# Hybrid gated-delta and state-space block with gates and retrieval layer

A Trainium2 kernel in Tile, and a series of changes to it. Each change is traced through the code, then its result is given.

The kernel walks `schedule()`: each "in" entry is a 16-k `product` of the split input against streamed weight units, and each "br" entry multiplies finished head outputs into `accg` or `accs[0]`. `Stream` loads raw weights on the sync queue, and ScalarE and VectorE cut each unit into `hi` and `lo`, which TensorE uses in three matmuls per k and token half. The heads (`gdn_gen`, `ssm_gen`), `small_gen` and the convolutions are generators in `Background`. Each k of a product calls `bg.step(1)`, which resumes at most one generator, at the earliest three steps after a plain yield, two after `yield -1`, eight after `yield 5`. Rotating tiles share the slots of their tag, a slot passes on only when the earlier tile's accesses are done, and `small_e[2]`, `zg`, `merged` and `bg.drain` order the generators against the main sequence.

## The inputs

The reference program's inputs, by name, type and shape:

~~~text
x: float32 [1, 256, 2048]
mix_norm_w: float32 [1, 2048]
w_in: float32 [1, 2048, 26720]
gate_b: float32 [1, 2, 2048]
ssm_conv_w: float32 [1, 4, 6144]
ssm_conv_b: float32 [1, 6144]
ssm_dt_bias: float32 [1, 64]
ssm_a_log: float32 [1, 64]
ssm_d: float32 [1, 64]
ssm_norm_w: float32 [1, 4096]
gdn_conv_w: float32 [1, 4, 8192]
gdn_dt_bias: float32 [1, 16]
gdn_a_log: float32 [1, 16]
gdn_norm_w: float32 [1, 256]
w_branch_ssm: float32 [1, 4096, 2048]
w_branch_gdn: float32 [1, 4096, 2048]
w_out: float32 [1, 2048, 2048]
ffn_norm_w: float32 [1, 2048]
peer_w_q: float32 [1, 2048, 2048]
peer_sub_keys: float32 [1, 8, 2, 128, 128]
peer_u: float32 [1, 16384, 2048]
peer_v: float32 [1, 16384, 2048]
final_norm_w: float32 [2048]
~~~

## The kernel

This version passes the check below. Parts that the changes do not touch are left out, as marked.

~~~python
from contextlib import ExitStack
import numpy as np
import concourse.bass as bass
import concourse.tile as tile
from concourse import mybir
F = mybir.dt.float32
FR = mybir.dt.float32r
F16 = mybir.dt.float16
U32 = mybir.dt.uint32
AF = mybir.ActivationFunctionType
OP = mybir.AluOpType
PSUM = bass.MemoryType.PSUM
DRAM = bass.MemoryType.DRAM
D = 2048
T = 256
EPS = 1e-6
NH = 16
NG = 8
GSCALE = 32768.0
SSM_BASE = 0
GDN_BASE = 10304
GATE_BASE = 22624
def in_proj_tiles():
    z, xs, b, c = 0, 4096, 8192, 9216
    dt = 10240
    gq, gk, gv = GDN_BASE, GDN_BASE + 2048, GDN_BASE + 4096
    gz = GDN_BASE + 8192
    bt = GDN_BASE + 12288
    def bc(g):
        return [(b + 128 * g, 128), (c + 128 * g, 128)]
    t = {"small": bc(0) + [(dt, 64), (bt, 16), (bt + 16, 16)]}
    for h in range(NH):
        t["qkv", h] = [(gq + 128 * h, 128), (gk + 128 * h, 128), (gv + 256 * h, 256)]
    for j in range(NH // 2):
        t["gz", j] = [(gz + 512 * j, 512)]
    for g in range(NG):
        t["sx", g] = [(xs + 512 * g, 512)]
        t["sz", g] = [(z + 512 * g, 512)]
    for g in (1, 3, 5):
# ... lines 40 to 43 left out
            t["gate", i, n] = [(GATE_BASE + 2048 * i + 512 * n, 512)]
    return t
def schedule():
    o = [("in", ("gz", 0)), ("in", "small")]
    for j in range(NH // 2):
        o.append(("in", ("qkv", 2 * j)))
        if j > 1:
            o.append(("br", "gdn", j - 2))
        o.append(("in", ("qkv", 2 * j + 1)))
        if j != 6:
            o.append(("in", ("gz", min(j + 1, 7))))
    o += [("in", ("gate", 1, 0)), ("in", ("gate", 1, 1)), ("br", "gdn", NH // 2 - 2),
          ("in", ("gate", 1, 2)), ("br", "gdn", NH // 2 - 1)]
    for g in range(NG):
        if g % 2:
            o.append(("in", ("bc", g)))
        o += [("in", ("sx", g)), ("in", ("sz", g))]
        if g:
            o.append(("br", "ssm", g - 1))
    o += [("in", ("gate", 1, 3)), ("in", ("gate", 0, 0)), ("in", ("gate", 0, 1)),
          ("br", "ssm", NG - 1), ("in", ("gate", 0, 2)), ("in", ("gate", 0, 3))]
    return o
class Stream:
    def __init__(self, tc, nc, ctx, units, raw_bufs, cut_bufs):
        self.nc, self.units = nc, units
        self.pr = ctx.enter_context(tc.tile_pool(name="wraw", bufs=raw_bufs))
        self.pc = ctx.enter_context(tc.tile_pool(name="wcut", bufs=cut_bufs))
        self.raw_bufs, self.ahead = raw_bufs, cut_bufs - 1
        self.raw, self.cut = {}, {}
        self.nl = self.ns = self.nu = 0
    def load(self, upto=10 ** 9):
        while self.nl < min(len(self.units), upto, self.ns + self.raw_bufs):
            ap, n = self.units[self.nl]
            t = self.pr.tile([128, 1024], F, name="raw")
            self.nc.sync.dma_start(t[:, :n], ap)
            self.raw[self.nl] = (t, n)
            self.nl += 1
    def split(self):
        t, n = self.raw.pop(self.ns)
        hi = self.pc.tile([128, 1024], FR, name="whi")
        lo = self.pc.tile([128, 1024], FR, name="wlo")
        self.nc.scalar.activation(hi[:, :n], t[:, :n], AF.Copy)
        self.nc.vector.tensor_tensor(lo[:, :n], t[:, :n], hi[:, :n].bitcast(F), op=OP.subtract)
        self.cut[self.ns] = (hi, lo)
        self.ns += 1
        self.load()
    def next(self):
        u = self.nu
        self.nu += 1
        while self.ns < len(self.units) and self.ns <= u + self.ahead:
            self.split()
        return self.cut.pop(u)
class Background:
    def __init__(self, cool=3):
        self.q, self.clock, self.cool = [], 0, cool
    def add(self, gen):
        e = [gen, -10 ** 9, False]
        self.q.append(e)
        return e
    def _run(self, e):
        try:
            e[1] = self.clock + (next(e[0]) or 0)
            self.q.append(e)
        except StopIteration:
            e[2] = True
    def step(self, n=1):
        self.clock += 1
        for _ in range(n):
            for i, e in enumerate(self.q):
                if self.clock - e[1] >= self.cool:
                    self.q.pop(i)
                    self._run(e)
                    break
    def drain(self, es):
        while not all(e[2] for e in es):
            self.clock += 1
            e = self.q.pop(0)
            self._run(e)
def bc_ap(ap, n, parts=128):
    return bass.AP(tensor=ap.tensor, offset=ap.offset, ap=[[0, parts], [1, n]])
def block(ctx, tc, nc, I, out, dbg=None):
    cp = ctx.enter_context(tc.tile_pool(name="consts", bufs=1))
    T16 = ctx.enter_context(tc.tile_pool(name="act", bufs=4))
    big = ctx.enter_context(tc.tile_pool(name="big", bufs=4, space=PSUM))
    psp = ctx.enter_context(tc.tile_pool(name="psp", bufs=4, space=PSUM))
    dram = ctx.enter_context(tc.tile_pool(name="dram", bufs=1, space=DRAM))
    V, S, G, PE = nc.vector, nc.scalar, nc.gpsimd, nc.tensor
    order = schedule()
    tiles = in_proj_tiles()
    wide = {}
    units = []
    def add_units(name, off, count, n):
        src = I[name]
        for u in range(count):
            units.append((bass.AP(tensor=src.tensor, offset=src.offset + off + u * 128 * n,
                                  ap=[[n, 128], [1, n]]), n))
    off = 0
    for o in order:
        if o[0] == "in":
            w = sum(n for _, n in tiles[o[1]])
            wide[o[1]] = w
            add_units("w_in", off, 8, 2 * w)
            off += D * w
        else:
            add_units("w_" + o[1], o[2] * 512 * D, 8, 1024)
    add_units("w_out", 0, 32, 1024)
# ... lines 150 to 154 left out
    def big_tile():
        return big.tile([128, 512], F, name="acc")
    def ps_tile():
        return psp.tile([128, 512], F, name="pst")
    half = cp.tile([128, 2], F, name="half")
    V.memset(half[:, 0:1], -0.5)
    V.memset(half[:, 1:2], 0.5)
    warm = cp.tile([128, 1], F, name="warm")
    S.activation(warm, half[:, 0:1], AF.Exp)
    cst = cp.tile([128, 5 * 128], F, name="cst")
    ident, triu, bigm, ones, iota = (cst[:, 128 * i:128 * (i + 1)] for i in range(5))
    norms = cp.tile([128, 32], F, name="norms")
    S.dma_start(norms, I["norms"])
    w1, w2 = norms[:, 0:16], norms[:, 16:32]
    cols = cp.tile([128, 530], F, name="cols")
    gcw = cols[:, 0:256].rearrange("p (c k) -> p c k", k=4)
    scw = cols[:, 256:448].rearrange("p (c k) -> p c k", k=4)
    scb, snw, gnw = cols[:, 448:496], cols[:, 496:528], cols[:, 528:530]
    rows = cp.tile([128, 240], F, name="rows")
    xs = T16.tile([128, 2, D], F, name="t16")
    strm = Stream(tc, nc, ctx, units, 4, 3)
    first = ExitStack()
    xt = first.enter_context(tc.tile_pool(name="first", bufs=1)).tile([128, 16, T], F, name="xt")
    for n, (k0, k1) in enumerate(((0, 2), (2, 4), (4, 8), (8, 12), (12, 16))):
        nc.sync.dma_start(xt[:, k0:k1, :], I["xt"][:, k0:k1, :])
        strm.load(n + 1)
    bg = Background()
    def halve():
        V.tensor_scalar(cols[:, 0:496], cols[:, 0:496], 0.5, None, op0=OP.mult)
    def power(dst, src, which, n):
        G.tensor_tensor(dst, src, half[:, which:which + 1].to_broadcast([128, n]), op=OP.pow)
    def tr(dst, src):
        PE.transpose(dst, src, ident)
    def row_scale(r, m, parts):
        V.tensor_reduce(m, parts, axis=mybir.AxisListType.X, op=OP.add)
        V.tensor_scalar(m, m, 1.0 / D, EPS, op0=OP.mult, op1=OP.add)
        power(r, m, 0, 2)
    xh = T16.tile([128, 16, T], FR, name="t16")
    xl = T16.tile([128, 16, T], FR, name="t16")
    sqp = cp.tile([128, 2, 4], F, name="sqp")
    junk = cp.tile([128, 512], F, name="junk")
    def split_t(hi, lo, src, scale):
        S.activation(hi, src, AF.Identity, scale=scale)
        V.scalar_tensor_tensor(lo, src, scale, hi.bitcast(F), op0=OP.mult, op1=OP.subtract)
    def x_part(k2):
        for k in (2 * k2, 2 * k2 + 1):
            split_t(xh[:, k, :], xl[:, k, :], xt[:, k, :], w1[:, k:k + 1])
    r1h = cp.tile([128, 2], F, name="r1h")
    q4 = cp.tile([128, 2], F, name="q4")
    r1 = cp.tile([128, 2], F, name="r1")
    def x_hook(k):
        if k == 0:
            x_part(2)
        if k % 2 and k // 2 + 3 < 8:
            x_part(k // 2 + 3)
        if k % 3 == 2 and k < 12:
            c = slice(k // 3 * 512, k // 3 * 512 + 512)
            nc.sync.dma_start(xs[:, :, c], I["x"][:, c].rearrange("(a p) c -> p a c", p=128))
        if k == 5:
            nc.sync.dma_start(cols, I["cols"])
            nc.sync.dma_start(cst, I["cst"][:, :640])
        if k >= 8:
            x_square((k - 8) // 2, k % 2)
        if k == 15:
            nc.sync.dma_start(rows, bc_ap(I["rows"], 240))
            halve()
            m1 = cp.tile([128, 2], F, name="m1")
            row_scale(r1, m1, sqp)
            V.tensor_scalar(r1h, r1, 0.5, None, op0=OP.mult)
            V.tensor_scalar(q4, m1, 4.0 * EPS, None, op0=OP.mult)
    def x_square(n, tb):
        S.activation(junk, xs[:, tb, n * 512:(n + 1) * 512], AF.Square, accum_out=sqp[:, tb, n:n + 1])
    x_part(0)
    strm.split()
    x_part(1)
    accg = T16.tile([128, 2, D], F, name="t16")
    def product(lhs, nk, w, kpu, hook=None):
        ps = [big_tile() for _ in range(2)]
        for u in range(nk // kpu):
            hi, lo = strm.next()
            for a in range(kpu):
                k = u * kpu + a
                h_, l_ = hi[:, a * w:(a + 1) * w], lo[:, a * w:(a + 1) * w]
                for tb in range(2):
                    xa, xb = lhs(k, tb)
                    o = ps[tb][:, :w]
                    PE.matmul(o, xa, h_, start=k == 0, stop=False)
                    PE.matmul(o, xa, l_, start=False, stop=False)
                    PE.matmul(o, xb, h_, start=False, stop=k == nk - 1)
                if hook:
                    hook(k)
                bg.step(1)
        return ps
    def x_lhs(k, tb):
        return xh[:, k, tb * 128:(tb + 1) * 128], xl[:, k, tb * 128:(tb + 1) * 128]
    raw0 = cp.tile([128, 2, 352], F, name="raw0")
    dt = cp.tile([128, 2, 80], F, name="dt")
    acs = cp.tile([128, 2, 80], F, name="acs")
    ecs = cp.tile([128, 80], F, name="ecs")
    nec = cp.tile([128, 16], F, name="nec")
    toe = cp.tile([128, 80], F, name="toe")
    beta = cp.tile([128, 2, 16], F, name="beta")
    racs = dram.tile([80, 2, 128], F, name="racs")
    def small_gen():
        sm = raw0[:, :, 256:352]
        tmp = aux[:, 2].rearrange("p a b -> p (a b)")
        x_, e_, s_, s2, p_ = (tmp[:, 160 * i:160 * (i + 1)].rearrange("p (a b) -> p a b", a=2) for i in range(5))
        V.tensor_tensor(x_[:, :, :64], sm[:, :, :64], rows[:, None, 0:64].to_broadcast([128, 2, 64]), op=OP.add)
        V.tensor_tensor(x_[:, :, 64:], sm[:, :, 80:], rows[:, None, 64:80].to_broadcast([128, 2, 16]), op=OP.add)
        V.scalar_tensor_tensor(e_, x_, -1.0, x_, op0=OP.mult, op1=OP.max)
        S.activation(e_, e_, AF.Exp, scale=-1.0)
        S.activation(beta, sm[:, :, 64:80], AF.Tanh, scale=0.5)
        al = cp.tile([128, 80], F, name="al")
        S.activation(al, rows[:, 80:160], AF.Exp)
        V.tensor_scalar(beta, beta, 0.5, 0.5, op0=OP.mult, op1=OP.add)
        V.tensor_scalar(s_, e_, 2.0, None, op0=OP.add)
        V.reciprocal(s_, s_)
        V.tensor_tensor(s_, s_, e_, op=OP.mult)
        V.tensor_tensor(s2, s_, s_, op=OP.mult)
        V.memset(p_, 2.0 / 19)
        yield
        for c in (17, 15, 13, 11, 9, 7, 5, 3, 1):
            if c % 6 == 5:
                yield
            V.tensor_tensor(p_, p_, s2, op=OP.mult)
            V.tensor_scalar(p_, p_, 2.0 / c, None, op0=OP.add)
        V.tensor_tensor(p_, p_, s_, op=OP.mult)
        V.scalar_tensor_tensor(dt, x_, 0.0, p_, op0=OP.max, op1=OP.add)
        V.scalar_tensor_tensor(x_, dt, -1.0, al[:, None, :].to_broadcast([128, 2, 80]), op0=OP.mult, op1=OP.mult)
        yield 5
        p = ps_tile()
        for tb in range(2):
            PE.matmul(p[:, tb * 80:(tb + 1) * 80], triu, x_[:, tb, :], start=True, stop=True)
        PE.matmul(p[:, 160:240], ones, x_[:, 0, :], start=True, stop=True)
        V.tensor_copy(acs, p[:, :160].rearrange("p (a b) -> p a b", a=2))
        V.tensor_tensor(toe, p[:, 160:240], acs[:, 0, :], op=OP.subtract)
        S.activation(ecs, acs[:, 1, :], AF.Exp)
        S.activation(toe, toe, AF.Exp)
        V.tensor_scalar(nec, ecs[:, 64:], -1.0, None, op0=OP.mult)
        yield
        p = ps_tile()
        for tb in range(2):
            tr(p[:80, tb * 128:(tb + 1) * 128], acs[:, tb, :])
        S.activation(aux[:80, 2, 0, :T], p[:80, :T], AF.Copy)
        S.dma_start(racs.rearrange("h a b -> h (a b)"), aux[:80, 2, 0, :T])
    mix = ExitStack()
    def conv(items, w, bias):
        for dst, src, c in items:
            S.activation(dst, src, AF.Identity, scale=w[:, c, 3:4], bias=0.0 if bias is None else bias[:, c:c + 1])
        for k in (2, 1, 0):
            s = 3 - k
            for dst, src, c in items:
                V.scalar_tensor_tensor(dst[:, s:], src[:, :T - s], w[:, c, k:k + 1], dst[:, s:], op0=OP.mult, op1=OP.add)
    def conv_silu(pool, src, nch, chunk_of, w, bias, dst):
        y = pool.tile([128, 4, T], F, name="t4", bufs=NT4[0])
# ... lines 310 to 316 left out
        th = pool.tile([128, 4, T], F, name="t4", bufs=NT4[0])
        for i0 in range(0, nch, 2):
            S.activation(th[:, i0:i0 + 2, :], y[:, i0:i0 + 2, :], AF.Tanh)
            V.scalar_tensor_tensor(dst[:, i0:i0 + 2, :], th[:, i0:i0 + 2, :], 1.0, y[:, i0:i0 + 2, :],
                                   op0=OP.add, op1=OP.mult)
    NT4 = [4]
    def gdn_gen(h, pt, zg, yref):
        def decay_rows():
            dT = mx.tile([128, 2, 128], F, name="dT")
            S.dma_start(dT, racs[64 + h:65 + h].to_broadcast([128, 2, 128]))
            return dT
        early = small_e[2]
        if early:
            dT = decay_rows()
        cT = mx.tile([128, 4, T], F, name="cT", bufs=3)
        yield from conv_silu(mx, lambda tb, i: pt[:, tb, i * 128:(i + 1) * 128], 4,
                             lambda i: (h, 16 + h, 32 + 2 * h, 33 + 2 * h)[i], gcw, None, cT)
        yield
        while not small_e[2]:
            yield
        if not early:
# ... lines 338 to 344 left out
        w4 = mx.tile([128, 4], F, name="w4", bufs=3)
# ... lines 346 to 350 left out
        nk = mx.tile([128, 2], F, name="nk", bufs=3)
        power(nk, w4[:, 2:4], 1, 2)
        for tb in range(2):
            V.scalar_tensor_tensor(dT[:, tb, :], dT[:, tb, :], acs[:, tb, 64 + h:65 + h],
                                   bigm, op0=OP.subtract, op1=OP.add)
        S.activation(dT, dT, AF.Exp)
        kt = mx.tile([128, 128], F, name="kt", bufs=3)
        S.activation(kt, pk[:, 2, :], AF.Copy)
        cc = mx.tile([128, 4], F, name="cc", bufs=3)
        V.reciprocal(cc[:, 0:2], w4[:, 2:4])
# ... lines 361 to 365 left out
        for c in range(2):
            s = slice(c * 128, (c + 1) * 128)
            PE.matmul(pa[:, c, :, :], cT[:, 1, s], cT[:, 0:2, s], start=True, stop=True)
        vp = mx.tile([128, 2, 256], F, name="vp", bufs=3)
        for tb in range(2):
            S.activation(vp[:, tb, :], pv[:, tb, :], AF.Identity, scale=nk[:, tb:tb + 1])
        at = mx.tile([128, 2, 2, 128], F, name="at", bufs=3)
# ... lines 373 to 375 left out
        def level(l):
            b = mx.tile([128, 2, 128], F, name="lev", bufs=4)
            G.tensor_tensor(b, at[:, :, 1, :], masks[:, l:l + 1, :].to_broadcast([128, 2, 128]), op=OP.mult)
            return b
        xx = mx.tile([128, 2, 2, 128], F, name="xx", bufs=3)
# ... lines 381 to 384 left out
        for l in range(1, 7):
            pm = ps_tile().rearrange("p (a c b) -> p a c b", c=2, a=2)
            for c in range(2):
                tr(pm[:, 0, c, :], xx[:, c, 1, :])
            S.activation(xx[:, :, 0, :], pm[:, 0], AF.Copy)
            yield -1
            pm = ps_tile()[:, :256].rearrange("p (c a) -> p c a", c=2)
            for c in range(2):
                PE.matmul(pm[:, c, :], b[:, c, :], xx[:, c, 0, :], start=True, stop=True)
            m = mx.tile([128, 2, 128], F, name="mm", bufs=4)
            S.activation(m, pm, AF.Copy)
            if l < 6:
                b = level(l + 1)
            yield -1
            pb = ps_tile()[:, :256].rearrange("p (c b) -> p c b", c=2)
            for c in range(2):
                PE.matmul(pb[:, c, :], m[:, c, :], xx[:, c, 1, :], start=True, stop=True)
            V.tensor_tensor(xx[:, :, 1, :], xx[:, :, 1, :], pb, op=OP.subtract)
            yield -1
        pu = ps_tile()
        PE.matmul(pu[:, :256], xx[:, 0, 1, :], vp[:, 0, :], start=True, stop=True)
        u0 = mx.tile([128, 256], F, name="u0")
        S.activation(u0, pu[:, :256], AF.Identity, scale=cc[:, 0:1])
        ud = mx.tile([128, 256], F, name="ud")
        V.tensor_scalar(ud, pu[:, :256], cc[:, 2:3], None, op0=OP.mult)
        yield
        o = mx.tile([128, 2, 256], F, name="o", bufs=2)
        so = mx.tile([128, 4], F, name="so", bufs=3)
        p = ps_tile().rearrange("p (a b) -> p a b", a=2)
        PE.matmul(p[:, 0, :], kt, ud, start=True, stop=True)
        PE.matmul(p[:, 1, :], at[:, 0, 0, :], u0, start=True, stop=True)
        st = mx.tile([128, 256], F, name="st")
        S.activation(st, p[:, 0, :], AF.Copy)
        V.tensor_copy(o[:, 0, :], p[:, 1, :])
        S.activation(junk[:, :256], p[:, 1, :], AF.Square, accum_out=so[:, 0:1])
        yield
        p = ps_tile().rearrange("p (a b) -> p a b", a=2)
        PE.matmul(p[:, 0, :], cT[:, 1, 128:], st, start=True, stop=True)
        PE.matmul(p[:, 1, :], cT[:, 0, 128:], st, start=True, stop=True)
        V.scalar_tensor_tensor(vp[:, 1, :], p[:, 0, :], nec[:, h:h + 1], vp[:, 1, :], op0=OP.mult, op1=OP.add)
        S.activation(o[:, 1, :], p[:, 1, :], AF.Identity, scale=ecs[:, 64 + h:65 + h])
        yield
        pu = ps_tile()
        PE.matmul(pu[:, :256], xx[:, 1, 1, :], vp[:, 1, :], start=True, stop=True)
        u1 = mx.tile([128, 256], F, name="u0")
        S.activation(u1, pu[:, :256], AF.Identity, scale=cc[:, 1:2])
        yield
        p = ps_tile()
        PE.matmul(p[:, :256], at[:, 1, 0, :], u1, start=True, stop=True)
        V.tensor_tensor(o[:, 1, :], o[:, 1, :], p[:, :256], op=OP.add)
        S.activation(junk[:, :256], o[:, 1, :], AF.Square, accum_out=so[:, 1:2])
        V.scalar_tensor_tensor(so[:, 2:4], so[:, 0:2], 1.0 / 256, w4[:, 0:2], op0=OP.mult, op1=OP.add)
        power(so[:, 2:4], so[:, 2:4], 0, 2)
        G.tensor_tensor(so[:, 2:4], so[:, 2:4], r1h, op=OP.mult)
        yield
        while not zg:
            yield
        for tb in range(2):
            V.scalar_tensor_tensor(o[:, tb, :], o[:, tb, :], so[:, 2 + tb:3 + tb],
                                   zg[0][:, tb, (h % 2) * 256:(h % 2) * 256 + 256], op0=OP.mult, op1=OP.mult)
        yield
        while h > 1 and ("gdn", h // 2 - 1) not in merged:
            yield
        if not yref:
            yref += [mx.tile([128, 4, T], FR, name=n, bufs=1) for n in ("yh", "yl")]
# ... lines 450 to 457 left out
    def bc_gen(src, groups):
        dst = mx.tile([128, 4, T], F, name="bcT")
        for i, g in enumerate(groups):
            bcT[g] = dst[:, 2 * i:2 * i + 2, :]
        yield from conv_silu(mx, src, 2 * len(groups),
                             lambda i: 32 + 8 * (i % 2) + groups[i // 2], scw, scb, dst)
    def ssm_gen(g, pt, bce, zg, yref):
        xT = mx.tile([128, 4, T], F, name="xT")
# ... lines 466 to 468 left out
        for c in range(2):
            sc = mx.tile([128, 8, 128], F, name="sc", bufs=2)
            S.dma_start(sc, racs[None, 8 * g:8 * g + 8, c, :].to_broadcast([128, 8, 128]))
            scs.append(sc)
        yield
        while not bce[2]:
            yield
        yield
        bT, cT = bcT[g][:, 0, :], bcT[g][:, 1, :]
        pc = ps_tile()
        tr(pc[:, 0:128], bT[:, 0:128])
        for c in range(2):
            s = slice(c * 128, (c + 1) * 128)
            PE.matmul(pc[:, 128 + c * 128:256 + c * 128], bT[:, s], cT[:, s], start=True, stop=True)
        bt = mx.tile([128, 128], F, name="bt")
        S.activation(bt, pc[:, 0:128], AF.Copy)
        cb = mx.tile([128, 2, 128], F, name="cb")
        V.tensor_tensor(cb, pc[:, 128:384].rearrange("p (a b) -> p a b", a=2),
                        triu[:, None, :].to_broadcast([128, 2, 128]), op=OP.mult)
        yield
        xdt = mx.tile([128, 2, 8, 64], F, name="xdt", bufs=1)
        y = mx.tile([128, 2, 512], F, name="ys", bufs=1)
        for tb in range(2):
# ... lines 492 to 496 left out
            V.tensor_tensor(y[:, tb, :].rearrange("p (h d) -> p h d", h=8), p3,
                            rows[:, 176 + 8 * g:184 + 8 * g, None].to_broadcast([128, 8, 64]), op=OP.mult)
            yield
        xe = mx.tile([128, 8, 64], F, name="xe", bufs=1)
        G.tensor_tensor(xe, xdt[:, 0], toe[:, 8 * g:8 * g + 8, None].to_broadcast([128, 8, 64]), op=OP.mult)
        for c in range(2):
            sc = scs[c]
            for hh in range(2):
                for i in range(4):
                    hd = 8 * g + 4 * hh + i
                    V.tensor_scalar(sc[:, 4 * hh + i, :], sc[:, 4 * hh + i, :], acs[:, c, hd:hd + 1], 0.0,
                                    op0=OP.subtract, op1=OP.min)
                q = sc[:, 4 * hh:4 * hh + 4, :]
                S.activation(q, q, AF.Exp)
# ... lines 511 to 517 left out
            if c == 0:
                PE.matmul(p2, bt, xe, start=True, stop=True)
                st = mx.tile([128, 512], F, name="sst", bufs=1)
                S.activation(st, p2, AF.Copy)
            else:
                PE.matmul(p2, cT[:, 128:], st, start=True, stop=True)
                yo = mx.tile([128, 8, 64], F, name="yo", bufs=1)
# ... lines 525 to 530 left out
        so = mx.tile([128, 4], F, name="sso")
# ... lines 532 to 541 left out
        yield
        while g and ("ssm", g - 1) not in merged:
            yield
        yref += [mx.tile([128, 4, T], FR, name=n, bufs=1) for n in ("yh", "yl")]
        yh, yl = yref
        for c2 in range(2):
# ... lines 548 to 555 left out
            yield
    def z_gate(ps, lst, zg):
        for tb in range(2):
            S.activation(zg[:, tb, :], ps[tb], AF.Tanh, scale=r1h[:, tb:tb + 1])
            V.scalar_tensor_tensor(zg[:, tb, :], zg[:, tb, :], 1.0, ps[tb], op0=OP.add, op1=OP.mult)
        lst.append(zg)
    def evac(ps, w, dst):
        for tb in range(2):
            S.activation(dst[:, tb, :w], ps[tb][:, :w], AF.Identity, scale=r1[:, tb:tb + 1])
    small_e = [None, 0, False]
    gens, ys, bcT, bcE, gts = {}, {}, {}, {}, {}
    zgs = {("gdn", j): [] for j in range(NH // 2)}
    def gate_tile(ps, i, n):
        if not closed["gdn"]:
            gt = aux[:, (2, 3, 0)[n]]
        elif not closed["ssm"]:
            gt = mx.tile([128, 2, 512], F, name="gt")
        else:
            gt = pp.tile([128, 2, 512], F, name="p4", bufs=6)
        if not closed["ssm"]:
            gb = mx.tile([128, 512], F, name="gb", bufs=1)
        else:
            gb = pp.tile([128, 512], F, name="p4", bufs=6)
        G.dma_start(gb, bass.AP(tensor=I["gate_b"].tensor, offset=I["gate_b"].offset + i * D + n * 512,
                                ap=[[0, 128], [1, 512]]))
        for tb in range(2):
            V.scalar_tensor_tensor(gt[:, tb, :], ps[tb], r1[:, tb:tb + 1], gb, op0=OP.mult, op1=OP.add)
        S.activation(gt, gt, AF.Tanh, scale=0.5)
        gts[i, n] = gt
    def apply_gate(i, n):
        a = accg if i else accs[0]
        s = slice(n * 512, (n + 1) * 512)
        V.scalar_tensor_tensor(a[:, :, s], gts.pop((i, n)), 1.0, a[:, :, s], op0=OP.add, op1=OP.mult)
        gone.add((i, n))
        if (1 - i, n) in gone:
            mixed_cols.append(n)
            (G if n < 2 else V).tensor_tensor(accs[0][:, :, s], accs[0][:, :, s], accg[:, :, s], op=OP.add)
    gone = set()
    mixed_cols, mts = [], []
    def mt_gen(n):
        if n == 3:
            yield 5
        for k2 in (2 * n, 2 * n + 1):
            p = ps_tile().rearrange("p (a b) -> p a b", a=2)
            for a in range(2):
                for tb in range(2):
                    tr(p[:, a, tb * 128:(tb + 1) * 128], accs[0][:, tb, (2 * k2 + a) * 128:(2 * k2 + a + 1) * 128])
            split_t(mh[:, 2 * k2:2 * k2 + 2, :], ml[:, 2 * k2:2 * k2 + 2, :], p, 0.5)
            yield
    accs = []
    merged = set()
    closed = {"gdn": False, "ssm": False}
    def branch(kind, j):
        bg.drain([gens[kind, j, i] for i in range(2 if kind == "gdn" else 1)])
        yh, yl = ys[kind, j]
        if kind == "ssm" and j == 0:
            accs.append(T16.tile([128, 2, D], F, name="t16"))
        acc = accg if kind == "gdn" else accs[0]
        for n in range(4):
            ps = product(lambda k, tb: (yh[:, k, tb * 128:(tb + 1) * 128], yl[:, k, tb * 128:(tb + 1) * 128]),
                         4, 512, 2)
            for tb in range(2):
                d = acc[:, tb, n * 512:(n + 1) * 512]
                if j == 0:
                    S.activation(d, ps[tb], AF.Copy)
                else:
                    V.tensor_tensor(d, d, ps[tb], op=OP.add)
        merged.add((kind, j))
        if j == (NH // 2 if kind == "gdn" else NG) - 1:
            closed[kind] = True
            for key in list(gts):
                if closed[("ssm", "gdn")[key[0]]]:
                    apply_gate(*key)
    mh = None
    for o in order:
        if o[0] == "br":
            branch(o[1], o[2])
            if o[1:] == ("ssm", NG - 1):
                mix.close()
                pp = ctx.enter_context(tc.tile_pool(name="peer", bufs=1))
                mh = pp.tile([128, 16, T], FR, name="m16", bufs=2)
                ml = pp.tile([128, 16, T], FR, name="m16", bufs=2)
            continue
        t = o[1]
        if t == ("sx", 0):
            mix.close()
            mix = ExitStack()
            mx = mix.enter_context(tc.tile_pool(name="ssm", bufs=2))
            NT4[0] = 5
            bcE[0] = bg.add(bc_gen(lambda tb, i: raw0[:, tb, i * 128:(i + 1) * 128], [0]))
        ps = product(x_lhs, 16, wide[t], 2, x_hook if t == ("gz", 0) else None)
        if t == ("gz", 0):
            first.close()
            aux = T16.tile([128, 4, 2, 512], F, name="t16")
            mx = mix.enter_context(tc.tile_pool(name="gdn", bufs=2))
            masks = mx.tile([128, 7, 128], F, name="masks", bufs=1)
            S.dma_start(masks, I["cst"][:, 640:].rearrange("p (a b) -> p a b", a=7))
        if t == "small":
            evac(ps, 352, raw0)
            small_e = bg.add(small_gen())
        elif t[0] == "qkv":
            h = t[1]
            pt = mx.tile([128, 2, 512], F, name="t4", bufs=NT4[0])
            evac(ps, 512, pt)
            if h % 2 == 0:
                ys["gdn", h // 2] = []
            gens["gdn", h // 2, h % 2] = bg.add(gdn_gen(h, pt, zgs["gdn", h // 2], ys["gdn", h // 2]))
        elif t[0] == "gz":
            z_gate(ps, zgs["gdn", t[1]], aux[:, (0, 1, 3)[t[1] % 3]])
        elif t[0] == "sx":
            g = t[1]
            pt = mx.tile([128, 2, 512], F, name="t4", bufs=NT4[0])
            evac(ps, 512, pt)
            zgs["ssm", g], ys["ssm", g] = [], []
            gens["ssm", g, 0] = bg.add(ssm_gen(g, pt, bcE[g], zgs["ssm", g], ys["ssm", g]))
        elif t[0] == "bc":
            g = t[1]
            pt = mx.tile([128, 2, 512], F, name="t4", bufs=NT4[0])
            evac(ps, wide[t], pt)
            groups = [g, g + 1] if g < 7 else [7]
            e = bg.add(bc_gen(lambda tb, i, pt=pt: pt[:, tb, i * 128:(i + 1) * 128], groups))
            for gg in groups:
                bcE[gg] = e
        elif t[0] == "sz":
            z_gate(ps, zgs["ssm", t[1]], mx.tile([128, 2, 512], F, name="zg"))
        else:
            gate_tile(ps, t[1], t[2])
            if closed[("ssm", "gdn")[t[1]]]:
                apply_gate(t[1], t[2])
        while mh is not None and mixed_cols:
            mts.append(bg.add(mt_gen(mixed_cols.pop(0))))
    if dbg is not None and "mixed" in dbg:
        for tb in range(2):
            nc.sync.dma_start(dbg["mixed"][tb * 128:(tb + 1) * 128, :], accs[0][:, tb, :])
    h = T16.tile([128, 2, D], F, name="t16")
    hh = T16.tile([128, 16, T], FR, name="t16")
    hl = T16.tile([128, 16, T], FR, name="t16")
    sqh = cp.tile([128, 2, 4], F, name="sqh")
    def h_gen(n):
        for c2 in range(2):
            p = ps_tile().rearrange("p (a b) -> p a b", a=2)
            for a in range(2):
                k = 4 * n + 2 * c2 + a
                for tb in range(2):
                    tr(p[:, a, tb * 128:(tb + 1) * 128], h[:, tb, k * 128:(k + 1) * 128])
            for a in range(2):
                k = 4 * n + 2 * c2 + a
                split_t(hh[:, k, :], hl[:, k, :], p[:, a, :], w2[:, k:k + 1])
            yield
    keys = T16.tile([128, 16, 128], F, name="t16")
    G.dma_start(keys, I["keys"].rearrange("p (a b) -> p a b", a=16))
    for n in range(4):
        xr = pp.tile([128, 2, 512], F, name="p4", bufs=6)
        for tb in range(2):
            S.dma_start(xr[:, tb, :], I["x"][tb * 128:(tb + 1) * 128, n * 512:(n + 1) * 512])
        ps = product(lambda k, tb: (mh[:, k, tb * 128:(tb + 1) * 128], ml[:, k, tb * 128:(tb + 1) * 128]), 16, 512, 2,
                     (lambda k: bg.drain(mts) if k == 10 else None) if n == 0 else None)
        for tb in range(2):
            V.tensor_tensor(h[:, tb, n * 512:(n + 1) * 512], ps[tb], xr[:, tb, :], op=OP.add)
        e = bg.add(h_gen(n))
        for tb in range(2):
            S.activation(junk, h[:, tb, n * 512:(n + 1) * 512], AF.Square, accum_out=sqh[:, tb, n:n + 1])
    bg.drain([e])
    m2 = cp.tile([128, 2], F, name="m2")
    r2 = cp.tile([128, 2], F, name="r2")
    row_scale(r2, m2, sqh)
    if dbg is not None and "h" in dbg:
        for tb in range(2):
            nc.sync.dma_start(dbg["h"][tb * 128:(tb + 1) * 128, :], h[:, tb, :])
    def h_lhs(k, tb):
        return hh[:, k, tb * 128:(tb + 1) * 128], hl[:, k, tb * 128:(tb + 1) * 128]
    tv, i1f, i2f = (pp.tile([128, 2, 8, 16], F, name=n) for n in ("tv", "i1f", "i2f"))
    pos = pp.tile([128, 2, 8, 16], U32, name="pos")
    def top16(vals, idx, src, n):
        tmp = pp.tile([128, 256], F, name="tk_tmp", bufs=2)
        V.max(vals[:, 0:8], src)
        V.max_index(idx[:, 0:8], vals[:, 0:8], src)
        V.match_replace(tmp[:, :n], vals[:, 0:8], src, -3.0e38)
        V.max(vals[:, 8:16], tmp[:, :n])
        V.max_index(idx[:, 8:16], vals[:, 8:16], tmp[:, :n])
    def score_gen(i, q):
        qT = pp.tile([128, 4, T], F, name="p4", bufs=6)
# ... lines 738 to 744 left out
        sc = pp.tile([128, 2, 4, 128], F, name="p4", bufs=6)
# ... lines 746 to 753 left out
        for tb in range(2):
            for hd in (2 * i, 2 * i + 1):
                sv = pp.tile([128, 2, 16], F, name="sv", bufs=2)
                si = pp.tile([128, 2, 16], U32, name="si", bufs=2)
# ... lines 758 to 762 left out
                cand = pp.tile([128, 16, 16], F, name="cand", bufs=1)
# ... lines 764 to 767 left out
    gdr = dram.tile([32, 128, 128, 8], F, name="gdr")
    hdr = dram.tile([32, 128, 4, T], F, name="hdr")
    iob = pp.tile([128, 128], F16, name="iob")
    V.tensor_copy(iob, iota)
    i1T = pp.tile([128, T], F16, name="i1T")
    i2T = pp.tile([128, T], F16, name="i2T")
    gp = pp.tile([128, 2, T], F16, name="gp")
    def gate_gen(score_es):
        while not all(e[2] for e in score_es):
            yield
        for tb in range(2):
            pi = pp.tile([128, 128], U32, name="pi", bufs=1)
            pf = pp.tile([128, 2, 128], F, name="pf", bufs=1)
            sel = pp.tile([128, 3, 128], F, name="sel", bufs=1)
# ... lines 782 to 787 left out
            for s, src in ((0, i1f), (1, i2f)):
                for h4 in range(0, 8, 4):
                    for hd in range(h4, h4 + 4):
                        e = pp.tile([128, 16, 16], F, name="cand", bufs=1)
# ... lines 792 to 799 left out
            sm = pp.tile([128, 8], F, name="sm", bufs=1)
# ... lines 801 to 810 left out
            gf = pp.tile([128, 128], F, name="gf", bufs=1)
# ... lines 812 to 815 left out
        def build(n):
            ts = slice(4 * n, 4 * n + 4)
            oa = pp.tile([128, 4, 128], F16, name="oa", bufs=3)
            ob = pp.tile([128, 4, 128], F16, name="ob", bufs=1)
            b2 = pp.tile([128, 2, 4, 128], F16, name="b2", bufs=3)
            io = iob[:, None, :].to_broadcast([128, 4, 128])
            V.tensor_tensor(oa, io, i1T[:, ts, None].to_broadcast([128, 4, 128]), op=OP.is_equal)
            V.tensor_tensor(ob, io, i2T[:, ts, None].to_broadcast([128, 4, 128]), op=OP.is_equal)
            G.tensor_tensor(b2, ob[:, None, :, :].to_broadcast([128, 2, 4, 128]),
                            gp[:, :, ts, None].to_broadcast([128, 2, 4, 128]), op=OP.mult)
            return oa, b2
        stages = T16.tile([128, 4, 128, 8], F, name="t16")
# ... lines 828 to 845 left out
    for i in range(4):
        ps = product(h_lhs, 16, 512, 2)
        q = pp.tile([128, 2, 512], F, name="p4", bufs=6)
# ... lines 849 to 852 left out
    def act_gen(u, ps):
        a_ = pp.tile([128, 2, 512], F, name="p4", bufs=6)
        for tb in range(2):
            S.activation(a_[:, tb, :], ps[tb], AF.Gelu, scale=r2[:, tb:tb + 1])
        ht = pp.tile([128, 4, T], F, name="ht", bufs=1)
# ... lines 858 to 866 left out
    def gate_load(qg, half):
        ks = slice(16 * half, 16 * half + 16)
        src = gdr[ks, :, qg * 16:qg * 16 + 16, :].rearrange("k p i t -> p k i t")
        S.dma_start(gg[qg % 2][:, ks], src)
    def coef_load(qd):
        hq = pp.tile([128, 4, T], F, name="p4", bufs=6)
        S.dma_start(hq, hdr[qd])
        return hq
    def coef(qd, hq):
        g_ = gg[(qd // 4) % 2][:, :, (qd % 4) * 4:(qd % 4) * 4 + 4, :].rearrange("p k i t -> p i k t")
        h4 = hq.rearrange("p i (k t) -> p i k t", k=32)
        V.tensor_tensor(h4, h4, g_, op=OP.mult)
        hi, lo = cf[:, 0, qd % 2], cf[:, 1, qd % 2]
        S.activation(hi, hq, AF.Copy)
        V.tensor_tensor(lo, hq, hi.bitcast(F), op=OP.subtract)
    for u in range(32):
        if u == 31:
            bg.drain([ge])
            gg = [pp.tile([128, 32, 16, 8], F, name="m16", bufs=2) for _ in range(2)]
# ... lines 886 to 891 left out
        if u == 30:
            cf = T16.tile([128, 2, 2, 4, T], FR, name="t16")
    acc = [[big_tile() for _ in range(2)] for _ in range(2)]
    sqf = cp.tile([128, 2, 4], F, name="sqf")
    m3 = cp.tile([128, 2], F, name="m3")
    r3 = cp.tile([128, 2], F, name="r3")
# ... lines 898 to 910 left out
    def residual(hv, tb):
        for n in (2 * hv, 2 * hv + 1):
            d = h[:, tb, n * 512:(n + 1) * 512]
            V.tensor_tensor(d, acc[tb][n], d, op=OP.add)
            S.activation(junk, d, AF.Square, accum_out=sqf[:, tb, n:n + 1])
    def weigh(tb):
        G.tensor_tensor(h[:, tb, :1024], h[:, tb, :1024], fw[:, :1024], op=OP.mult)
    def final(tb):
        t1 = slice(tb, tb + 1)
        V.tensor_reduce(m3[:, t1], sqf[:, tb, :], axis=mybir.AxisListType.X, op=OP.add)
        V.tensor_scalar(m3[:, t1], m3[:, t1], 1.0 / D, EPS, op0=OP.mult, op1=OP.add)
        power(r3[:, t1], m3[:, t1], 0, 1)
        if tb == 0:
            weigh(1)
        d0, d1 = h[:, tb, :1024], h[:, tb, 1024:]
        S.activation(d0, d0, AF.Identity, scale=r3[:, t1])
        V.scalar_tensor_tensor(d1, d1, r3[:, t1], fw[:, 1024:], op0=OP.mult, op1=OP.mult)
        S.dma_start(out[tb * 128:(tb + 1) * 128, :1024], d0)
        nc.sync.dma_start(out[tb * 128:(tb + 1) * 128, 1024:], d1)
    held = []
    for i2, hv in v_order:
        qd = i2 // 4
        if hv == 0:
# ... lines 934 to 939 left out
            if i2 == 120:
                fw = T16.tile([128, D], F, name="t16")
# ... lines 942 to 963 left out
def lay_out(inputs):
    f = {k: np.asarray(v) for k, v in inputs.items()}
    A = {}
# ... lines 967 to 975 left out
    def branch(w):
        return np.ascontiguousarray(w.reshape(8, 2, 2, 128, 4, 512).transpose(0, 4, 1, 3, 2, 5)).ravel()
    def square(w):
        return np.ascontiguousarray(w.reshape(8, 2, 128, -1, 512).transpose(3, 0, 2, 1, 4)).ravel()
# ... lines 980 to 989 left out
    A["xt"] = np.ascontiguousarray(f["x"][0].T.reshape(16, 128, T).transpose(1, 0, 2))
    def cols(a):
        return a.reshape(-1, 128).T
    def taps(a):
        return a.reshape(4, -1, 128).transpose(2, 1, 0).reshape(128, -1)
# ... lines 995 to 1011 left out
def kernel(**inputs):
    import concourse.bacc as _bacc
    from concourse.bass_utils import run_bass_kernel_spmd as _run
    A = lay_out(inputs)
    nc = _bacc.Bacc("TRN2", target_bir_lowering=False, num_devices=1)
    I = {k: nc.dram_tensor(k, a.shape, mybir.dt.from_np(a.dtype), kind="ExternalInput").ap() for k, a in A.items()}
    out = nc.dram_tensor("out", (T, D), F, kind="ExternalOutput").ap()
    with tile.TileContext(nc) as tc, ExitStack() as ctx:
        ctx.enter_context(tc.manual_schedule())
        block(ctx, tc, nc, I, out)
    r = _run(nc, [A], core_ids=[0])
    return r.results[0]["out"].reshape(1, T, D)
~~~

## The check

Each version is built for the chip and then run in the instruction-level simulator with its race detector on. The run must end, and the outputs must be finite and agree with the reference within bounds. A version can fail by a data race (a PSUM bank conflict among them), a semaphore race, a deadlock, NaN or inf, wrong values, a read of memory that it has not written, or a refusal by the build. The simulator fills memory that was never written with NaN and refuses most reads of bytes that still belong to an earlier tile. Tile gives a tile its slot at its first write; tiles of one tag take their slots in the order in which the code first writes them, while other ready work may be reordered; a deadlock over slots is found when the kernel is built.

## Change 1, to the kernel above

~~~diff
--- before.py
+++ after.py
@@ -295,8 +295,9 @@
         p = ps_tile()
         for tb in range(2):
             tr(p[:80, tb * 128:(tb + 1) * 128], acs[:, tb, :])
-        S.activation(aux[:80, 2, 0, :T], p[:80, :T], AF.Copy)
-        S.dma_start(racs.rearrange("h a b -> h (a b)"), aux[:80, 2, 0, :T])
+        aT = mx.tile([128, 4, T], F, name="t4", bufs=NT4[0])
+        S.activation(aT[:80, 0, :], p[:80, :T], AF.Copy)
+        S.dma_start(racs.rearrange("h a b -> h (a b)"), aT[:80, 0, :])
     mix = ExitStack()
     def conv(items, w, bias):
         for dst, src, c in items:
~~~

The transposed copy of acs that small_gen sends to racs is staged in a new t4 tile, aT, instead of in aux[:, 2]. Two things are to be checked: whether a t4 slot comes free for aT using only reads emitted before its first write, and whether the DMA into racs reads only the part of aT that the Copy from p has written.

Count steps from the start of the qkv 0 product, 16 per product. `small_gen` has six yields, one of them `yield 5`, so its seven turns are due at steps 1, 4, 7, 10, 13, 21 and 24; `aT` is written in the last. Tag t4 of the gdn pool has `NT4 = [4]` slots. Head 0's `pt` is written after step 16, its `y` and `th` in `conv_silu`, and head 1's `pt` only after step 32. So `aT` meets at most three holders and takes the fourth slot without waiting for anyone. Its one reader, `S.dma_start(racs...)`, is the very next line, so it is emitted before head 1 asks for a slot.

The two transposes fill `p[:80, 0:256]`. The Copy writes `aT[:80, 0, :]`, which is 80 partitions by `T` = 256 columns. The DMA reads exactly that slice, and `racs` holds 80 x 2 x 128 values, the same count. Nothing touches `aT[:, 1:]` or partitions 80 to 127. `small_e[2]` turns true only after this DMA is emitted, and both calls of `decay_rows` stand behind that flag.

Verdict: it passes the check.

Result: the version passed the check.

## Change 2, to the kernel above

~~~diff
--- before.py
+++ after.py
@@ -257,7 +257,7 @@
     racs = dram.tile([80, 2, 128], F, name="racs")
     def small_gen():
         sm = raw0[:, :, 256:352]
-        tmp = aux[:, 2].rearrange("p a b -> p (a b)")
+        tmp = mx.tile([128, 4, T], F, name="t4", bufs=NT4[0]).rearrange("p a b -> p (a b)")
         x_, e_, s_, s2, p_ = (tmp[:, 160 * i:160 * (i + 1)].rearrange("p (a b) -> p a b", a=2) for i in range(5))
         V.tensor_tensor(x_[:, :, :64], sm[:, :, :64], rows[:, None, 0:64].to_broadcast([128, 2, 64]), op=OP.add)
         V.tensor_tensor(x_[:, :, 64:], sm[:, :, 80:], rows[:, None, 64:80].to_broadcast([128, 2, 16]), op=OP.add)
~~~

The scratch tmp of small_gen becomes a t4 tile of the gdn pool instead of aux[:, 2]. Two things are to be checked: whether the four t4 slots suffice for pt, y and th of gdn_gen while tmp is held across small_gen's yields, and whether the five 160-column views fit in tmp and are each written before they are read.

Count steps from the start of the qkv 0 product. `small_gen` takes its first turn at step 1 and writes `x_` there, so `tmp` is the first t4 tile to hold a slot. Its last readers are the matmuls on `x_[:, tb, :]` and `x_[:, 0, :]`, emitted in the sixth turn, due at step 21 after the `yield 5`. Head 0's `pt` is written after step 16, and its `y` and `th` follow in `conv_silu`. That makes four tiles for four slots, so none of them waits even while `tmp` is still held. The fifth t4 tile is head 1's `pt`, written after step 32; by then the last read of `tmp` is emitted, so its slot can pass on.

The new tile has 4 x 256 = 1024 columns per partition and the five views use 5 x 160 = 800. Two additions fill `x_`, columns 0 to 63 and 64 to 79 of both halves. `e_` comes from `x_`, `s_` from `e_`, `s2` from `s_`, and `p_` from a memset before the polynomial loop. Every view is written whole before its first read.

Verdict: it passes the check.

Result: the version passed the check.

## Change 3, to the kernel above

~~~diff
--- before.py
+++ after.py
@@ -44,14 +44,12 @@
             t["gate", i, n] = [(GATE_BASE + 2048 * i + 512 * n, 512)]
     return t
 def schedule():
-    o = [("in", ("gz", 0)), ("in", "small")]
+    o = [("in", "small")]
     for j in range(NH // 2):
         o.append(("in", ("qkv", 2 * j)))
         if j > 1:
             o.append(("br", "gdn", j - 2))
-        o.append(("in", ("qkv", 2 * j + 1)))
-        if j != 6:
-            o.append(("in", ("gz", min(j + 1, 7))))
+        o += [("in", ("qkv", 2 * j + 1)), ("in", ("gz", j))]
     o += [("in", ("gate", 1, 0)), ("in", ("gate", 1, 1)), ("br", "gdn", NH // 2 - 2),
           ("in", ("gate", 1, 2)), ("br", "gdn", NH // 2 - 1)]
     for g in range(NG):
@@ -178,6 +176,11 @@
     for n, (k0, k1) in enumerate(((0, 2), (2, 4), (4, 8), (8, 12), (12, 16))):
         nc.sync.dma_start(xt[:, k0:k1, :], I["xt"][:, k0:k1, :])
         strm.load(n + 1)
+    for tb in range(2):
+        nc.sync.dma_start(xs[:, tb, :], I["x"][tb * 128:(tb + 1) * 128, :])
+    nc.sync.dma_start(cols, I["cols"])
+    nc.sync.dma_start(cst, I["cst"][:, :640])
+    nc.sync.dma_start(rows, bc_ap(I["rows"], 240))
     bg = Background()
     def halve():
         V.tensor_scalar(cols[:, 0:496], cols[:, 0:496], 0.5, None, op0=OP.mult)
@@ -207,16 +210,9 @@
             x_part(2)
         if k % 2 and k // 2 + 3 < 8:
             x_part(k // 2 + 3)
-        if k % 3 == 2 and k < 12:
-            c = slice(k // 3 * 512, k // 3 * 512 + 512)
-            nc.sync.dma_start(xs[:, :, c], I["x"][:, c].rearrange("(a p) c -> p a c", p=128))
-        if k == 5:
-            nc.sync.dma_start(cols, I["cols"])
-            nc.sync.dma_start(cst, I["cst"][:, :640])
-        if k >= 8:
-            x_square((k - 8) // 2, k % 2)
-        if k == 15:
-            nc.sync.dma_start(rows, bc_ap(I["rows"], 240))
+        if 6 <= k < 14:
+            x_square((k - 6) % 4, (k - 6) // 4)
+        if k == 14:
             halve()
             m1 = cp.tile([128, 2], F, name="m1")
             row_scale(r1, m1, sqp)
@@ -228,6 +224,7 @@
     strm.split()
     x_part(1)
     accg = T16.tile([128, 2, D], F, name="t16")
+    aux = T16.tile([128, 4, 2, 512], F, name="t16")
     def product(lhs, nk, w, kpu, hook=None):
         ps = [big_tile() for _ in range(2)]
         for u in range(nk // kpu):
@@ -562,9 +559,7 @@
     def evac(ps, w, dst):
         for tb in range(2):
             S.activation(dst[:, tb, :w], ps[tb][:, :w], AF.Identity, scale=r1[:, tb:tb + 1])
-    small_e = [None, 0, False]
-    gens, ys, bcT, bcE, gts = {}, {}, {}, {}, {}
-    zgs = {("gdn", j): [] for j in range(NH // 2)}
+    gens, zgs, ys, bcT, bcE, gts = {}, {}, {}, {}, {}, {}
     def gate_tile(ps, i, n):
         if not closed["gdn"]:
             gt = aux[:, (2, 3, 0)[n]]
@@ -643,14 +638,12 @@
             mx = mix.enter_context(tc.tile_pool(name="ssm", bufs=2))
             NT4[0] = 5
             bcE[0] = bg.add(bc_gen(lambda tb, i: raw0[:, tb, i * 128:(i + 1) * 128], [0]))
-        ps = product(x_lhs, 16, wide[t], 2, x_hook if t == ("gz", 0) else None)
-        if t == ("gz", 0):
+        ps = product(x_lhs, 16, wide[t], 2, x_hook if t == "small" else None)
+        if t == "small":
             first.close()
-            aux = T16.tile([128, 4, 2, 512], F, name="t16")
             mx = mix.enter_context(tc.tile_pool(name="gdn", bufs=2))
             masks = mx.tile([128, 7, 128], F, name="masks", bufs=1)
             S.dma_start(masks, I["cst"][:, 640:].rearrange("p (a b) -> p a b", a=7))
-        if t == "small":
             evac(ps, 352, raw0)
             small_e = bg.add(small_gen())
         elif t[0] == "qkv":
@@ -658,10 +651,10 @@
             pt = mx.tile([128, 2, 512], F, name="t4", bufs=NT4[0])
             evac(ps, 512, pt)
             if h % 2 == 0:
-                ys["gdn", h // 2] = []
+                zgs["gdn", h // 2], ys["gdn", h // 2] = [], []
             gens["gdn", h // 2, h % 2] = bg.add(gdn_gen(h, pt, zgs["gdn", h // 2], ys["gdn", h // 2]))
         elif t[0] == "gz":
-            z_gate(ps, zgs["gdn", t[1]], aux[:, (0, 1, 3)[t[1] % 3]])
+            z_gate(ps, zgs["gdn", t[1]], aux[:, t[1] % 2])
         elif t[0] == "sx":
             g = t[1]
             pt = mx.tile([128, 2, 512], F, name="t4", bufs=NT4[0])
~~~

The small tile becomes the first product, each gz tile follows its qkv pair, aux is declared earlier with gates alternating between two parts, and the constants and xs load up front. Two things are to be checked: whether every reader of aux[:, t[1] % 2] is emitted before z_gate or gate_tile rewrites that part, and whether x_square, halve and row_scale precede every use of their results.

`z_gate` for pair j rewrites `aux[:, j % 2]`, last used by pair j-2. The readers of that gate are heads 2(j-2) and 2(j-2)+1. `schedule()` places `("br", "gdn", j - 2)` ahead of `("gz", j)`, and `branch` opens with `bg.drain` of those two heads, so every read is emitted first. `gate_tile` takes parts 2, 3 and 0. Part 2 belonged to `small_gen`, whose end every head waits for; part 3 was unused; part 0 last held gate 6, and branch 6 drains heads 12 and 13 before `("gate", 1, 2)`. The heads' pace holds too: qkv 1, a gz tile, qkv 2 and qkv 3, 64 steps, separate head 0 from head 3, as in the kernel above. Gate j is emitted before head 2j+2 is added, so a wait on `zg` holds only the two `o` slots of its own pair.

The loads of `xs`, `cols`, `cst` and `rows` are emitted before the small product. In its hook, k = 6 to 13 gives the pairs n = 0..3, tb = 0 and then tb = 1, filling all eight columns of `sqp`. At k = 14 come `halve` and `row_scale`. Outside the hook, the first use of `r1` is `evac` after the product, and the first use of the halved `cols` is in later generators. `xs` is last read at k = 13, so `accg` can inherit its t16 slot in branch 0.

Verdict: it passes the check.

Result: the version passed the check.

## Change 4, on top of change 2

~~~diff
--- before.py
+++ after.py
@@ -50,8 +50,8 @@
         if j > 1:
             o.append(("br", "gdn", j - 2))
         o.append(("in", ("qkv", 2 * j + 1)))
-        if j != 6:
-            o.append(("in", ("gz", min(j + 1, 7))))
+        if j:
+            o.append(("in", ("gz", j)))
     o += [("in", ("gate", 1, 0)), ("in", ("gate", 1, 1)), ("br", "gdn", NH // 2 - 2),
           ("in", ("gate", 1, 2)), ("br", "gdn", NH // 2 - 1)]
     for g in range(NG):
@@ -257,7 +257,7 @@
     racs = dram.tile([80, 2, 128], F, name="racs")
     def small_gen():
         sm = raw0[:, :, 256:352]
-        tmp = mx.tile([128, 4, T], F, name="t4", bufs=NT4[0]).rearrange("p a b -> p (a b)")
+        tmp = aux[:, 3].rearrange("p a b -> p (a b)")
         x_, e_, s_, s2, p_ = (tmp[:, 160 * i:160 * (i + 1)].rearrange("p (a b) -> p a b", a=2) for i in range(5))
         V.tensor_tensor(x_[:, :, :64], sm[:, :, :64], rows[:, None, 0:64].to_broadcast([128, 2, 64]), op=OP.add)
         V.tensor_tensor(x_[:, :, 64:], sm[:, :, 80:], rows[:, None, 64:80].to_broadcast([128, 2, 16]), op=OP.add)
@@ -661,7 +661,7 @@
                 ys["gdn", h // 2] = []
             gens["gdn", h // 2, h % 2] = bg.add(gdn_gen(h, pt, zgs["gdn", h // 2], ys["gdn", h // 2]))
         elif t[0] == "gz":
-            z_gate(ps, zgs["gdn", t[1]], aux[:, (0, 1, 3)[t[1] % 3]])
+            z_gate(ps, zgs["gdn", t[1]], aux[:, t[1] % 2])
         elif t[0] == "sx":
             g = t[1]
             pt = mx.tile([128, 2, 512], F, name="t4", bufs=NT4[0])
~~~

Later gz tiles move behind their own qkv pairs, their gates alternate between aux[:, 0] and aux[:, 1], and small_gen's tmp moves to aux[:, 3]. Two things are to be checked: whether all readers of a gate's aux part are drained before z_gate or gate_tile rewrites it, and whether gdn_gen instances waiting on zg release their o slots before a later head first writes o.

Branch j-2 drains both readers of `aux[:, j % 2]` before `("gz", j)`, and branch 6 drains part 0 before `("gate", 1, 2)`; the first place holds. Heads 0 and 1 find their gate filled by gz 0, so no wait on `zg` holds up their `o`. What decides is `cT`, with three slots.

Count steps from qkv 0. `small_gen` ends at step 24, and head 0 goes on at 26 at the earliest. Before its last read of `cT`, the matmuls with `st`, lie 18 `yield -1` and five plain yields: 51 steps undisturbed. Products qkv 1, 2 and 3 now follow directly, so head 1 joins after step 32, head 2 after 48 and head 3 after 64. One turn per step is shared. At step 64 head 0 has passed at most 16 of the 18, leaving five turns, now one in four steps: not before step 81.

Head 3 has only `conv_silu` ahead of its first `cT` write, a stretch that delays every head alike, while heads 0, 1 and 2 hold all three slots. That Vector instruction waits. The Trainium skill's PSUM page calls the Vector queue strict FIFO, so later `lo` subtractions stall: raw slots stay held, the next `l_` matmuls stop TensorE, and head 0's read stands behind them. The circle is closed.

Verdict: it deadlocks.

Result: the version deadlocked.

~~~text
DeadlockException: Deadlock detected!
Tile cT_1508 (needed by I-1643, InstTensorScalarPtr from kernel.py::320) is waiting for a slot of tag 'cT' (without tag= or offset=, a tile's tag is its name) of pool 'gdn' (bufs=3); all of that tag's slots are held by cT_1218, cT_689, cT_932.
Tile raw_1650 (needed by I-1651, InstDMACopy from kernel.py::78) is waiting for a slot of tag 'raw' (without tag= or offset=, a tile's tag is its name) of pool 'wraw' (bufs=4); all of that tag's slots are held by raw_1527, raw_1559, raw_1594, raw_1620.
If the tiles on a line above must be live at the same time, raise bufs= for their tag or give some of them another tag.
  line 1019, in kernel: with tile.TileContext(nc) as tc, ExitStack() as ctx:
~~~

## Change 5, to the kernel above

~~~diff
--- before.py
+++ after.py
@@ -82,8 +82,11 @@
         t, n = self.raw.pop(self.ns)
         hi = self.pc.tile([128, 1024], FR, name="whi")
         lo = self.pc.tile([128, 1024], FR, name="wlo")
-        self.nc.scalar.activation(hi[:, :n], t[:, :n], AF.Copy)
-        self.nc.vector.tensor_tensor(lo[:, :n], t[:, :n], hi[:, :n].bitcast(F), op=OP.subtract)
+        step = n if self.ns else n // 2
+        for c in range(0, n, step):
+            s = slice(c, c + step)
+            self.nc.scalar.activation(hi[:, s], t[:, s], AF.Copy)
+            self.nc.vector.tensor_tensor(lo[:, s], t[:, s], hi[:, s].bitcast(F), op=OP.subtract)
         self.cut[self.ns] = (hi, lo)
         self.ns += 1
         self.load()
~~~

The first weight unit is split into hi and lo in two column halves, while later units are still split in one pass. Two things are to be checked: whether the two slices together cover every column of whi and wlo that product reads from that unit, and whether each half's subtraction reads only the columns of hi that its own activation has already written.

`self.ns` is 0 only for the first unit, since `self.ns += 1` follows the loop. That unit belongs to `("gz", 0)`, whose width is 512, so n = 2 x 512 = 1024 and `step` is 512. `range(0, 1024, 512)` gives the slices 0:512 and 512:1024, which are all columns of the tile. `product` is called with `kpu` 2 and reads `hi[:, a * w:(a + 1) * w]` for a = 0 and 1, so each matmul operand is exactly one of the two slices. For every later unit `step` is n, the range has one element, and the single pass covers 0:n, such as 704 columns for the small tile.

Within one trip, ScalarE writes `hi[:, s]` and VectorE then subtracts the same `hi[:, s]` from `t[:, s]` into `lo[:, s]`. All three operands use the one slice `s`, so a subtraction depends on the activation printed just above it and touches no column of the other half. The raw tile is read by four instructions instead of two, all emitted before `self.load()` asks for another slot, so the release of `t` still follows its last reader.

Verdict: it passes the check.

Result: the version passed the check.

## Change 6, to the kernel above

~~~diff
--- before.py
+++ after.py
@@ -436,7 +436,7 @@
         V.scalar_tensor_tensor(so[:, 2:4], so[:, 0:2], 1.0 / 256, w4[:, 0:2], op0=OP.mult, op1=OP.add)
         power(so[:, 2:4], so[:, 2:4], 0, 2)
         G.tensor_tensor(so[:, 2:4], so[:, 2:4], r1h, op=OP.mult)
-        yield
+        yield -1
         while not zg:
             yield
         for tb in range(2):
~~~

The yield after the scaling of so in gdn_gen becomes yield -1, so Background may resume that generator one step sooner. Two things are to be checked: whether the changed interleaving still lets every rotating gdn tile, o and so included, be released before its slot is needed, and whether the multiply of o by so[:, 2 + tb] waits for the GpSimd write of so.

A yield emits no instruction, and apart from polls of `zg` and `merged` the number of turns stays the same; only this one wait shrinks from three steps to two. The last reads of `cT`, `xx`, `vp` and `u1` are emitted before it. Across it live `o`, with two slots, and `so`, with three, and resuming sooner brings their next reads forward. Count steps from qkv 0. Head 0 goes on at step 26 and, undisturbed, reaches this yield at 26 + 36 + 21 = 83. Head 2 enters after step 64 and has 3 + 36 + 3 steps of printed yields before its first write of `o`: not before 107. An earlier turn can cost another head a step. Head 0's last `cT` read, due undisturbed at 77, has three steps in hand before head 3 is even added, after step 80.

`power(so[:, 2:4], ...)` and the multiply by `r1h` are GpSimd instructions emitted before the yield; the multiply of `o` by `so[:, 2 + tb:3 + tb]` is a Vector instruction emitted after it, in the same generator. Its read of `so` therefore follows both writes in the code, and the access recorded on that tile makes Vector wait for GpSimd whatever step resumes the generator.

Verdict: it passes the check.

Result: the version passed the check.

## Change 7, on top of change 3

~~~diff
--- before.py
+++ after.py
@@ -254,7 +254,7 @@
     racs = dram.tile([80, 2, 128], F, name="racs")
     def small_gen():
         sm = raw0[:, :, 256:352]
-        tmp = aux[:, 2].rearrange("p a b -> p (a b)")
+        tmp = mx.tile([128, 4, T], F, name="t4", bufs=NT4[0]).rearrange("p a b -> p (a b)")
         x_, e_, s_, s2, p_ = (tmp[:, 160 * i:160 * (i + 1)].rearrange("p (a b) -> p a b", a=2) for i in range(5))
         V.tensor_tensor(x_[:, :, :64], sm[:, :, :64], rows[:, None, 0:64].to_broadcast([128, 2, 64]), op=OP.add)
         V.tensor_tensor(x_[:, :, 64:], sm[:, :, 80:], rows[:, None, 64:80].to_broadcast([128, 2, 16]), op=OP.add)
@@ -292,8 +292,9 @@
         p = ps_tile()
         for tb in range(2):
             tr(p[:80, tb * 128:(tb + 1) * 128], acs[:, tb, :])
-        S.activation(aux[:80, 2, 0, :T], p[:80, :T], AF.Copy)
-        S.dma_start(racs.rearrange("h a b -> h (a b)"), aux[:80, 2, 0, :T])
+        aT = mx.tile([128, 4, T], F, name="t4", bufs=NT4[0])
+        S.activation(aT[:80, 0, :], p[:80, :T], AF.Copy)
+        S.dma_start(racs.rearrange("h a b -> h (a b)"), aT[:80, 0, :])
     mix = ExitStack()
     def conv(items, w, bias):
         for dst, src, c in items:
~~~

In small_gen both the scratch tmp and the staging of transposed acs move from aux[:, 2] to t4 tiles. Two things are to be checked: whether tmp, aT and gdn_gen's pt, y and th can share four t4 slots with each reused slot's last read emitted before the next first write, and whether tmp's last reader precedes the first write of aT if it inherits that slot.

Count steps from the start of the qkv 0 product, which follows the small product. `tmp` is first written at step 1 and last read by the matmuls on `x_` in `small_gen`'s sixth turn, due at step 21. `aT` is written in the seventh, due at step 24. Head 0's `pt` comes after step 16, with its `y` and `th` in `conv_silu`. Before `tmp` is done, at most `tmp`, `pt`, `y` and `th` are live: four tiles for four slots. After that, `aT` stands in place of `tmp`, again four. Head 1's `pt` is written only after step 32; by then the DMA on the line after its Copy, the one reader of `aT`, is emitted, so a slot comes free.

If `aT` takes over the slot of `tmp`, the order is fixed inside one generator. The matmuls on `x_` fill `p`, `V.tensor_copy(acs, ...)` reads that `p`, a yield follows, and the next turn transposes `acs` into the `p` that the Copy to `aT` reads. The two matmuls that fill `p[:, :160]` are thus ahead by data, and the third, with `ones`, is emitted before `acs` is copied. The DMA reads `aT[:80, 0, :]`, all of it written by the Copy.

Verdict: it passes the check.

Result: the version passed the check.
